# A change to a kernel

A Trainium2 kernel in Tile. Each change is traced through the code before it is run; then its result is given, and at the end why.

## The inputs

From the reference program:

~~~python
D_MODEL = 1024
BATCH = 1
SEQ = 2048
DEPTH = 1
CHUNK = 64
CONV_A_GROUPS = 8
CONV_A_GROUP_DIM = D_MODEL // 16
CONV_A_DIM = CONV_A_GROUPS * CONV_A_GROUP_DIM
CONV_A_WIDTH = 3
DN_HEADS = 4
DN_HEAD_DIM = D_MODEL // 8
DN_DIM = DN_HEADS * DN_HEAD_DIM
DN_CONV_WIDTH = 4
MIX_DIM = CONV_A_DIM + DN_DIM
IN_PROJ_DIM = 3 * CONV_A_DIM + 4 * DN_DIM + 2 * DN_HEADS
N_GROUPS = 4
EXPERTS_PER_GROUP = 8
N_EXPERTS = N_GROUPS * EXPERTS_PER_GROUP
TOP_K = 2
EXPERT_FF = D_MODEL // 2
MOE_BLOCK = 128
EPS = 1e-6
kernel_name = "hybrid_conv_deltanet_hmoe_block"
_drawn_inputs = setup_inputs
def setup_inputs(seed: int = 0) -> dict:
    key = jax.random.key(seed)
    ks = jax.random.split(key, 18)
    f32 = jnp.float32
    def normal(k, shape, scale):
        return jax.random.normal(k, shape, f32) * scale
    def gain(k, shape):
        return 1.0 + 0.05 * jax.random.normal(k, shape, f32)
    dt = jnp.exp(jax.random.uniform(ks[7], (DEPTH, DN_HEADS), f32, math.log(1e-3), math.log(1e-1)))
    return {
        "x": normal(ks[0], (BATCH, SEQ, D_MODEL), 1.0),
        "mix_norm_g": gain(ks[1], (DEPTH, D_MODEL)),
        "w_in": normal(ks[2], (DEPTH, D_MODEL, IN_PROJ_DIM), D_MODEL ** -0.5),
        "conv_a_w": normal(ks[3], (DEPTH, CONV_A_WIDTH, CONV_A_DIM), CONV_A_WIDTH ** -0.5),
        "conv_a_norm_g": gain(ks[4], (DEPTH, CONV_A_DIM)),
        "dn_conv_w": normal(ks[5], (DEPTH, DN_CONV_WIDTH, 3 * DN_DIM), DN_CONV_WIDTH ** -0.5),
        "dn_a_log": jnp.log(jax.random.uniform(ks[6], (DEPTH, DN_HEADS), f32, 1.0, 16.0)),
        "dn_dt_bias": dt + jnp.log(-jnp.expm1(-dt)),
        "dn_norm_g": gain(ks[8], (DEPTH, DN_HEAD_DIM)),
        "w_out": normal(ks[9], (DEPTH, MIX_DIM, D_MODEL), MIX_DIM ** -0.5),
        "ffn_norm_g": gain(ks[10], (DEPTH, D_MODEL)),
        "router_group_w": normal(ks[11], (DEPTH, D_MODEL, N_GROUPS), D_MODEL ** -0.5),
        "router_expert_w": normal(ks[12], (DEPTH, D_MODEL, N_EXPERTS), D_MODEL ** -0.5),
        "w_gate": normal(ks[13], (DEPTH, N_EXPERTS, D_MODEL, EXPERT_FF), D_MODEL ** -0.5),
        "w_up": normal(ks[14], (DEPTH, N_EXPERTS, D_MODEL, EXPERT_FF), D_MODEL ** -0.5),
        "w_down": normal(ks[15], (DEPTH, N_EXPERTS, EXPERT_FF, D_MODEL), EXPERT_FF ** -0.5),
        "final_norm_g": gain(ks[16], (D_MODEL,)),
    }
def setup_inputs(seed=0):
    import zlib
    import numpy as np
    out = dict(_drawn_inputs(seed))
    spreads = {}
    factors = {}
    for name, (base, spread) in spreads.items():
        noise = np.random.default_rng([zlib.crc32(name.encode()), seed]).standard_normal(out[name].shape)
        drawn = base * np.exp(spread * noise) if base else spread * noise
        out[name] = __import__('jax').numpy.asarray(drawn.astype(out[name].dtype))
    for name, factor in factors.items():
        out[name] = (out[name] * factor).astype(out[name].dtype)
    return out
~~~

## The kernel

This version passes the check below. Parts that the changes do not touch are left out, as marked.

~~~python
from contextlib import ExitStack, nullcontext
import concourse.bass as bass
import concourse.tile as tile
from concourse import mybir
from concourse.bass import ds
from concourse._compat import with_exitstack
F32 = mybir.dt.float32
F16 = mybir.dt.float16
BF16 = mybir.dt.bfloat16
I32 = mybir.dt.int32
AF = mybir.ActivationFunctionType
OP = mybir.AluOpType
AX = mybir.AxisListType.X
PSUM = bass.MemoryType.PSUM
DRAM = bass.MemoryType.DRAM
P = 128
S = 2048
D = 1024
KT = D // P
NT = S // P
NB = 4
TB = S // NB
CB = TB // P
H = 4
EPS = 1e-6
WS = 64.0
NE = 32
FF = 512
def bc(ap, shape):
    return ap.to_broadcast(shape)
@with_exitstack
def hybrid_block(ctx, tc, x, mix_g, w_in, ca_w, ca_g, dn_w, a_log, dt_bias, dn_g, w_out,
# ... lines 33 to 35 left out
    V, A, G, T = nc.vector, nc.scalar, nc.gpsimd, nc.tensor
    consts = ctx.enter_context(tc.tile_pool(name="consts", bufs=1))
    dram = ctx.enter_context(tc.tile_pool(name="dram", bufs=1, space=DRAM))
# ... lines 39 to 41 left out
    jmp = consts.tile([P, P], F32, name="jmp")
    G.iota(jmp, pattern=[[1, P]], base=0, channel_multiplier=-1, allow_small_or_imprecise_dtypes=True)
    id32 = consts.tile([P, P], F32, name="id32")
    V.tensor_scalar(id32, jmp, 0.0, None, op0=OP.is_equal)
    id16 = consts.tile([P, P], F16, name="id16")
    G.tensor_scalar(id16, jmp, 0.0, None, op0=OP.is_equal)
    eps = consts.tile([P, 1], F32, name="eps")
    V.memset(eps, EPS)
    eps2 = consts.tile([P, 1], F32, name="eps2")
    V.memset(eps2, P * EPS * EPS)
    pcol = consts.tile([P, 73], F32, name="pcol")
    gw = consts.tile([P, KT], F32, name="gw")
    ydr = dram.tile([2, KT, P, S], F16, name="ydr")
    def weave(*parts):
        live = [[b + (e - b) * 0.5 / n, (e - b) / n, g] for g, n, b, e in parts if n]
        while live:
            m = min(live, key=lambda o: o[0])
            if next(m[2], 0) == 0:
                live.remove(m)
            m[0] += m[1]
    def seq(*gs):
        for g in gs:
            yield from g
    def prio(g, n):
        while True:
            with tc.high_priority(n):
                z = next(g, 0)
            if z == 0:
                return
            yield z
    def split(hi, lo, src, scale, eng=None):
        A.activation(hi, src, AF.Copy, scale=scale)
        (eng or V).scalar_tensor_tensor(lo, src, scale, hi, op0=OP.mult, op1=OP.subtract)
    def rsqrt(dst, src, scale, add=eps):
        A.activation(dst, src, AF.Ln, bias=add, scale=scale)
        A.activation(dst, dst, AF.Exp, scale=-0.5)
    with ExitStack() as ph1:
        cp = ph1.enter_context(tc.tile_pool(name="cp", bufs=1))
        hTp = ph1.enter_context(tc.tile_pool(name="hTp", bufs=1))
        wstp = ph1.enter_context(tc.tile_pool(name="wstp", bufs=2))
        whlp = ph1.enter_context(tc.tile_pool(name="whlp", bufs=6))
        accp = ph1.enter_context(tc.tile_pool(name="accp", bufs=2, space=PSUM))
        ahalo = cp.tile([P, 2], F32, name="ahalo")
        hT = [hTp.tile([P, 2, KT, TB], F16, name=f"hT{b}") for b in range(NB)]
        w_in_v = w_in[0].rearrange("(k p) c -> p k c", p=P)
        wbs = cp.tile([P, KT, 8], F32, name="wbs")
        wba = cp.tile([P, KT, 2, 8], F16, name="wba")
        ea = cp.tile([P, H], F32, name="ea")
        def load_w(c0):
            return halve_w(fetch_w(c0))
        def fetch_w(c0):
            st = wstp.tile([P, KT, P], F32, name="wst")
            nc.sync.dma_start(st, w_in_v[:, :, c0:c0 + P])
            return st
        def halve_w(st):
            w = whlp.tile([P, 2, KT, P], F16, name="whl")
            split(w[:, 0], w[:, 1], st, WS)
            return w
        def project(w, b):
            acc = accp.tile([P, TB], F32, name="acc")
            n = 0
            for k in range(KT):
                for i, j in ((0, 0), (0, 1), (1, 0)):
                    T.matmul(acc, w[:, i, k, :], hT[b][:, j, k, :], start=(n == 0), stop=(n == 3 * KT - 1))
                    n += 1
                    if n % 4 == 0:
                        yield 1
            return acc
        def slices(g, n):
            for _ in range(n):
                if next(g, 0) == 0:
                    return
                yield 1
# ... lines 115 to 129 left out
        if True:
            one = dn.enter_context(tc.tile_pool(name="one", bufs=1))
            lng = dn.enter_context(tc.tile_pool(name="lng", bufs=2))
            two = dn.enter_context(tc.tile_pool(name="two", bufs=2))
            dp = dn.enter_context(tc.tile_pool(name="dp", bufs=3, space=PSUM))
            rp = dn.enter_context(tc.tile_pool(name="rp", bufs=2, space=PSUM))
            op = dn.enter_context(tc.tile_pool(name="op", bufs=1, space=PSUM))
            gmix = one.tile([P, D], F32, name="gmix")
            nc.scalar.dma_start(gmix, mix_g[0:1, :].to_broadcast([P, D]))
            PSPL, PPIN, GPIN = 0,0,1
            def pin(ins, on):
                if on:
                    tc.keep_in_program_order(ins)
            def load_x(b, c):
                pool, tag = ((two, "cv"), (two, "cv"), (two, "raw"), (two, "raw"))[c] if b == 0 else (wstp, "wst")
                xt = pool.tile([P, D], F32, name="xt", tag=tag)
                nc.sync.dma_start(xt, x2[b * TB + c * P:b * TB + (c + 1) * P, :])
                return xt
            def prep(b, xs=None):
                ss = two.tile([P, CB], F32, name="ss")
                for c in range(CB):
                    xt = xs[c] if xs else load_x(b, c)
                    pool, tag = (whlp, "whl") if b else (lng, "kq")
                    hh = pool.tile([P, 2, D], F16, name="hh", tag=tag)
# ... lines 154 to 159 left out
                    for i in range(2):
                        pt = dp.tile([P, KT, P], F16, name="d")
# ... lines 162 to 166 left out
            def gate_cols(b):
                pb = dp.tile([P, CB, 2, 8], F32, name="d")
# ... lines 169 to 173 left out
                t8 = two.tile([P, CB, 8], F32, name="t8")
                A.activation(t8, pb[:, :, 1, :], AF.Copy, scale=1.0 / WS)
                ba = two.tile([P, CB, 8], F32, name="ba")
                V.scalar_tensor_tensor(ba, pb[:, :, 0, :], 1.0 / WS, t8, op0=OP.mult, op1=OP.add)
                yield 1
                g = cp.tile([P, 5, CB, H], F32, name=f"gates{b}")
# ... lines 180 to 185 left out
                z = two.tile([P, 5, CB, H], F32, name="sp")
# ... lines 187 to 200 left out
                pg = dp.tile([P, CB, H], F32, name="d")
# ... lines 202 to 205 left out
                g3 = two.tile([P, 3, CB * H], BF16, name="g3")
# ... lines 207 to 212 left out
                pt = dp.tile([48, P], BF16, name="d")
                pin(T.transpose(pt, g3.rearrange("p a b -> p (a b)"), idb), b and GPIN)
                gr = cp.tile([48, P], BF16, name=f"grow{b}")
                V.tensor_copy(gr, pt)
                gates[b] = (beta, nbeta, nG, eG, gr)
            dscr = dram.tile([H, NB, 2, CB, 8, 16, 16], F32, name="dscr")
            state = {}
            rawprev = {}
            def stage1(h, b, ws, X):
                raw = two.tile([P, 3, TB + 3], F32, name="raw")
# ... lines 223 to 229 left out
                halo = two.tile([P, 3, 3], F32, name="halo")
# ... lines 231 to 233 left out
                zr = lng.tile([P, TB], F32, name="zr", bufs=3)
                A.activation(zr, acc, AF.Copy, scale=1.0 / WS)
                cv = two.tile([P, CB, 3, P], F32, name="cv")
# ... lines 237 to 239 left out
                    def tap(j):
                        return raw[:, i, j:j + TB].rearrange("p (c t) -> p c t", t=P)
# ... lines 242 to 245 left out
                sg = one.tile([P, CB, 4, P], F32, name="sg")
# ... lines 247 to 256 left out
            SVN = 8
            def stage2(h, b, X):
# ... lines 259 to 261 left out
                q2 = lng.tile([P, CB, P], F32, name="q2")
                A.activation(q2, qT, AF.Square, scale=P * EPS ** 0.5)
                pk = dp.tile([P, CB, P], F32, name="d")
                for c in range(CB):
                    T.transpose(pk[:, c], kT[:, c], id32)
                kn = two.tile([P, 6, CB], F32, name="kn")
                junk = one.tile([P, P], F32, name="junk")
# ... lines 269 to 277 left out
                pG = dp.tile([P, CB, P], F32, name="d")
# ... lines 279 to 282 left out
                eG = one.tile([P, CB, P], F32, name="eG")
                A.activation(eG, pG, AF.Exp)
                T.matmul(pG, idb, bc(mneg[:, None, :], [P, CB, P]), start=False, stop=True, skip_group_check=True)
                DT = one.tile([P, CB, P], F32, name="DT")
                for c in range(CB):
                    A.activation(DT[:, c], pG[:, c], AF.Exp, bias=kn[:, 3, c:c + 1])
                eL = lng.tile([P, CB], F32, name="eL")
                A.copy(eL, eG[:, :, P - 1])
                kq = lng.tile([P, CB, 2, P], F32, name="kq")
                G.tensor_tensor(kq, cv[:, :, 0:2], bc(eG[:, :, None, :], [P, CB, 2, P]), op=OP.mult)
                kd = lng.tile([P, CB, P], F32, name="kd")
                V.tensor_tensor(kd, pk, bc(DT[:, :, P - 1:P], [P, CB, P]), op=OP.mult)
                yield 1
                E = two.tile([P, CB, P], F32, name="E")
                it = lng.tile([P, CB, P], F32, name="it")
                for c2 in range(2):
                    pk = dp.tile([P, 2, 2, P], F32, name="d")
# ... lines 300 to 311 left out
                fs = two.tile([32, 16, 16], F32, name="fs")
                nc.sync.dma_start(fs, de.rearrange("c k j i -> (c k) j i"))
                pt = dp.tile([P, CB, P], F32, name="d")
                for c in range(CB):
                    T.transpose(pt[:, c], cv[:, c, 2, :], id32)
                vt = lng.tile([P, CB, P], F32, name="vt")
                V.tensor_tensor(vt, pt, bc(kn[:, 2, :, None], [P, CB, P]), op=OP.mult)
                yield 1
                Ts = two.tile([32, 16, 16], F32, name="Ts")
                G.tensor_copy(Ts, id16r)
                pr = one.tile([32, 256], F32, name="pr")
# ... lines 323 to 330 left out
                d2 = two.tile([P, CB, 16], F32, name="d2")
# ... lines 332 to 335 left out
            def stage3(h, b, X):
# ... lines 337 to 340 left out
                Tm = one.tile([P, CB, P], F32, name="Tm")
# ... lines 342 to 344 left out
                U = lng.tile([P, CB, P], F32, name="U")
                V.transpose(U.rearrange("p c t -> p (c t)"), Tm.rearrange("p c t -> p (c t)"))
                def part(a, q):
                    return a.rearrange("p (g q w) -> p g q w", q=2, w=16)[:, :, q]
                py = dp.tile([P, CB, P // 2], F32, name="d")
# ... lines 350 to 355 left out
                px = dp.tile([P, CB, P // 2], F32, name="d")
# ... lines 357 to 362 left out
                py = dp.tile([P, CB, 32], F32, name="d")
# ... lines 364 to 370 left out
                px = dp.tile([P, CB, 32], F32, name="d")
# ... lines 372 to 378 left out
                pt = dp.tile([h2, CB, h2], F32, name="d")
# ... lines 380 to 383 left out
                py = dp.tile([P, CB, h2], F32, name="d")
# ... lines 385 to 388 left out
                px = dp.tile([h2, CB, h2], F32, name="d")
# ... lines 390 to 393 left out
                pO = op.tile([P, CB, P], F32, name="o")
                for c in range(CB):
                    first = b == 0 and c == 0
                    xr = vt[:, c]
                    if not first:
                        St = state[h]
                        pw = rp.tile([P, P], F32, name="r")
                        T.matmul(pw, kq[:, c, 0], St, start=True, stop=True)
                        xr = two.tile([P, P], F32, name="xr")
                        V.tensor_tensor(xr, vt[:, c], pw, op=OP.subtract)
                        yield 1
                    pv = rp.tile([P, P], F32, name="r")
                    T.matmul(pv, U[:, c], xr, start=True, stop=True)
                    vn = two.tile([P, P], F32, name="vn")
                    V.tensor_scalar(vn, pv, kn[:, 4, c:c + 1], None, op0=OP.mult)
                    yield 1
                    if not (b == NB - 1 and c == CB - 1):
                        pS = rp.tile([P, P], F32, name="r")
                        T.matmul(pS, kd[:, c], vn, start=True, stop=True)
                        Sn = two.tile([P, P], F32, name="Sn")
# ... lines 414 to 422 left out
                osq = one.tile([P, TB], F32, name="osq")
# ... lines 424 to 427 left out
                pn = dp.tile([P, TB], F32, name="d")
# ... lines 429 to 433 left out
            def store_y(m, b, y, pool):
                yh = pool.tile([P, 2, TB], F16, name="yh")
                split(yh[:, 0], yh[:, 1], y, 1.0)
                for i in range(2):
                    nc.sync.dma_start(ydr[i, m, :, b * TB:(b + 1) * TB], yh[:, i])
# ... lines 439 to 443 left out
            def main1(i):
                h, b, X = units[i]
                yield from stage1(h, b, wcache[h], X)
            where = {"acs": (two, "acs"), "au": (two, "raw"), "acv": (one, "sg"), "osq": (one, "osq"), "yh": (one, "yh"),
                     "pn": (dp, "d")}
            def at(name, shape):
                pool, tag = where[name]
                kw = {"acs": {"bufs": 1}, "acs2": {"bufs": 2}}.get(tag, {})
                return pool.tile(shape, F32, name=name, tag=tag, **kw)
# ... lines 453 to 479 left out
            def load_ws(ws, cols):
                for c0 in cols:
                    ws.append(load_w(c0))
                    yield 1
            def cols_a(m):
                return [c0 + P * m for c0 in (1024, 0, 512)]
            def main2():
                for m in range(4):
                    nxt = load_ws(wcache.setdefault(H + m + 1, []), cols_a(m + 1) if m < 3 else ())
                    for b in range(NB):
                        yield from conv_a(m, b, wcache[H + m])
                        next(nxt, 0)
# ... lines 492 to 496 left out
            prow = cp.tile([73, P], F32, name="prow")
# ... lines 498 to 502 left out
            alog = cp.tile([P, H], F32, name="alog")
            nc.sync.dma_start(alog, a_log.to_broadcast([P, H]))
            dtb = cp.tile([P, H], F32, name="dtb")
            nc.sync.dma_start(dtb, dt_bias.to_broadcast([P, H]))
            nc.sync.dma_start(wbs, w_in_v[:, :, 7 * 512:7 * 512 + 8])
            acc0 = [accp.tile([P, TB], F32, name="acc") for _ in range(2)]
            p0 = prep(0, xs)
            ws = wcache[0] = []
            def tile0(c):
                cs = slice(c * P, (c + 1) * P)
                for acc, w in zip(acc0, ws[0:2]):
                    n = 0
                    for k in range(KT):
                        for i, j in ((0, 0), (0, 1), (1, 0)):
                            T.matmul(acc[:, cs], w[:, i, k, :], hT[0][:, j, k, cs], start=(n == 0),
                                     stop=(n == 3 * KT - 1))
                            n += 1
# ... lines 520 to 529 left out
            pc = dp.tile([P, 512], F32, name="d")
# ... lines 531 to 535 left out
            tri = cp.tile([P, P], F32, name="tri")
            V.tensor_scalar(tri, jmp, 0.0, None, op0=OP.is_ge)
            idb = cp.tile([P, P], BF16, name="idb")
            V.tensor_copy(idb, id32)
            mneg = cp.tile([P, P], BF16, name="mneg")
            V.tensor_scalar(mneg, jmp, 0.0, -1e30, op0=OP.is_lt, op1=OP.mult)
            omean = cp.tile([P, P], F32, name="omean")
            V.memset(omean, 1.0 / P)
            mtmp = one.tile([P, 7, P], F32, name="mtmp", tag="sg")
# ... lines 545 to 548 left out
            def blocks(k):
                V.tensor_scalar(sh[:, 0, :], pi, k, None, op0=OP.arith_shift_right)
                V.tensor_scalar(sh[:, 1, :], ji, k, None, op0=OP.arith_shift_right)
                V.tensor_copy(pf[:, 0:2, :], sh)
            lmask = []
            Yz = cp.tile([P, CB, P], F32, name="Yz")
# ... lines 555 to 559 left out
            lmask = cp.tile([P, P], F32, name="lmask")
            V.tensor_tensor(lmask, pf[:, 2, :], pf[:, 0, :], op=OP.mult)
            blocks(4)
            bd = cp.tile([P, 8], F32, name="bd")
            V.tensor_tensor(bd, pf[:, 0, 0:8], pf[:, 1, :].rearrange("p (b i) -> p b i", i=16)[:, :, 0], op=OP.is_equal)
            blocks(6)
            bones = cp.tile([P, P], F32, name="bones")
            V.tensor_tensor(bones, pf[:, 0, :], pf[:, 1, :], op=OP.is_equal)
            V.tensor_scalar(bones, bones, 1.0 / 64, None, op0=OP.mult)
            sel = cp.tile([48, 16], BF16, name="sel")
            V.tensor_tensor(sel, idb[0:48, 0:16], idb[0:48, 16:32], op=OP.add)
            V.tensor_tensor(sel, sel, idb[0:48, 32:48], op=OP.add)
            id16r = cp.tile([32, 16, 16], F32, name="id16r")
# ... lines 573 to 578 left out
            PREP = (12, 10, 10)
            GTN, GTP = 5, 1000
            PRP = 0
# ... lines 582 to 604 left out
            o1 = ctx.enter_context(tc.tile_pool(name="o1", bufs=2, side="right", reuse_waits="tile"))
            o2 = ctx.enter_context(tc.tile_pool(name="o2", bufs=2, side="right", reuse_waits="tile"))
            opj = ctx.enter_context(ExitStack())
            wop = opj.enter_context(tc.tile_pool(name="wop", bufs=1, side="right", reuse_waits="tile"))
            yp = opj.enter_context(tc.tile_pool(name="yp", bufs=2, side="right", reuse_waits="tile"))
            ap = ph1.enter_context(tc.tile_pool(name="ap", bufs=1, reuse_waits="tile"))
            app = ph1.enter_context(tc.tile_pool(name="app", bufs=2, space=PSUM, reuse_waits="tile"))
            where.update({n: (ap, n) for n in ("au", "acv", "osq", "yh")}, pn=(app, "pn"), acs=(ap, "acs2"))
            wo = wop.tile([P, 2, KT, D], F16, name="wo")
            w_out_v = w_out[0].rearrange("(k p) c -> p k c", p=P)
            def load_wo():
                for k in range(KT):
                    st = wstp.tile([P, D], F32, name="wst")
                    nc.sync.dma_start(st, w_out_v[:, k, :])
                    split(wo[:, 0, k], wo[:, 1, k], st, WS)
                    yield 1
# ... lines 621 to 625 left out
    if dbg.get("stop") == "y":
        return
    IO = bass.IndirectOffsetOnAxis
    SYNC = mybir.DependencyInfo(mybir.DependencyClass.Sync, mybir.DependencyReason.DATA)
    NSP = 3
    NST = 2
    C1 = P
    CAPS = [C1, C1, C1, 216, 188, 176, 172, 164, 160, 156, 152, 148, 148, 144, 144, 144, 140, 136, 136, 136,
            132, 132, 128, 128, 124, 124, 124, 120, 120, 120, 116, 112]
    NB2 = 2 * NE
    LAST = 3
    ACS = 4.0
    acc_d = dram.tile([S, D], F32, name="acc_d")
    h2_d = dram.tile([S, 2 * D], F16, name="h2_d")
    gt_d = dram.tile([S * NE, 1], F32, name="gt_d")
    rt = ctx.enter_context(tc.tile_pool(name="rt", bufs=1, reuse_waits="tile"))
    moe = ctx.enter_context(ExitStack())
    mw = moe.enter_context(tc.tile_pool(name="mw", bufs=2, reuse_waits="tile"))
    mst = moe.enter_context(tc.tile_pool(name="mst", bufs=5, reuse_waits="tile"))
    stages = [mst]
    psA = moe.enter_context(tc.tile_pool(name="psA", bufs=3, space=PSUM, reuse_waits="tile"))
    psT = moe.enter_context(tc.tile_pool(name="psT", bufs=2, space=PSUM, reuse_waits="tile"))
    psL = moe.enter_context(tc.tile_pool(name="psL", bufs=2, space=PSUM, reuse_waits="tile"))
    psB = moe.enter_context(tc.tile_pool(name="psB", bufs=1, space=PSUM, reuse_waits="tile"))
    W = {}
    lastw = [None]
    nstage = [0]
    def stage(pool=None):
        if pool is None:
            nstage[0] += 1
            pool = stages[nstage[0] % len(stages)]
        return pool.tile([P, D], F32, name="mst")
    def load_part(key, e, i):
        if i < 2:
            if i == 0:
                W[key, 0] = mw.tile([P, 2, KT, 2, FF], F16, name="wgu")
# ... lines 662 to 669 left out
        else:
            w = mw.tile([P, 2, FF // P, D], F16, name="wd")
# ... lines 672 to 678 left out
    def load_expert(key, e):
        for i in range(3):
            yield from load_part(key, e, i)
    OH = rt.tile([P, 2, NT, NE], F16, name="OH")
    Ms = rt.tile([P, NT + 1, NE], F16, name="Ms")
    V.memset(Ms[:, 0], 0.0)
    pos = rt.tile([P, 2, NT], F32, name="pos")
    tok = rt.tile([P, NT], F32, name="tok")
    G.iota(tok, pattern=[[P, NT]], base=-S, channel_multiplier=1, allow_small_or_imprecise_dtypes=True)
    trs = rt.tile([P, P], F16, name="trs")
    V.tensor_scalar(trs, jmp, 0.0, None, op0=OP.is_gt)
    on16 = rt.tile([P, P], F16, name="on16")
    V.memset(on16, 1.0)
    iot = rt.tile([P, max(CAPS)], F32, name="iot")
    G.iota(iot, pattern=[[1, max(CAPS)]], base=0, channel_multiplier=0, allow_small_or_imprecise_dtypes=True)
    mhalf = rt.tile([P, 4], F32, name="mhalf")
    V.memset(mhalf, -0.5)
    pcolf = rt.tile([P, 1], F32, name="pcolf")
    G.iota(pcolf, pattern=[[0, 1]], base=0, channel_multiplier=1, allow_small_or_imprecise_dtypes=True)
    caps = rt.tile([NE, NE], F32, name="caps")
    for r, c in enumerate(CAPS):
        if r == 0 or CAPS[r - 1] != c:
            G.memset(caps[:, r:], float(c))
    dn8 = rt.tile([P, 8], F32, name="dn8")
    V.tensor_scalar(dn8, iot[:, 0:8], -1.0, 16.0, op0=OP.mult, op1=OP.add)
    wrs = o1.tile([P, KT, 36], F32, name="wrs", tag="hx", bufs=1)
    nc.scalar.dma_start(wrs[:, :, 0:4], rg_w[0].rearrange("(k p) c -> p k c", p=P))
    nc.scalar.dma_start(wrs[:, :, 4:36], re_w[0].rearrange("(k p) c -> p k c", p=P))
    wr = rt.tile([P, KT, 2, 36], F16, name="wr")
    for k in range(KT):
        split(wr[:, k, 0, :], wr[:, k, 1, :], wrs[:, k], gw[:, k:k + 1])
    CM = max(CAPS)
    tabT = psB.tile([NE, CM], F32, name="tabT", tag="b")
    tabE = rt.tile([NE, CM], F16, name="tabE")
    tabG = rt.tile([P, NE, 2], I32, name="tabG")
    tabS = rt.tile([P, NE, 2], I32, name="tabS")
    gix = rt.tile([P, NE, 2], I32, name="gix")
    gfx = rt.tile([P, NE, 2], F32, name="gfx")
    selT = rt.tile([NE, NST], F16, name="selT")
    sbig = rt.tile([P, NE], F32, name="sbig")
    sidf = rt.tile([P, NSP], F32, name="sidf")
    sid = rt.tile([1, NSP], I32, name="sid")
    def latest(*es):
        es = [e.engine for e in es or (A, V)]
        found = {}
        for i in reversed(nc.cur_bb.bb.instructions):
            if i.engine in es:
                found.setdefault(i.engine, i)
                if len(found) == len(es):
                    return list(found.values())
    def first_of(oh, val, shape, n):
        V.scalar_tensor_tensor(oh, val, 0.0, bc(dn8[:, None, 0:n] if len(shape) == 3 else dn8[:, 0:n], shape),
                               op0=OP.is_ge, op1=OP.mult)
        m = o2.tile([P, CB, 1], F32, name="fm")
        V.tensor_reduce(m, oh, axis=AX, op=OP.max)
        V.tensor_tensor(oh, oh, bc(m, shape), op=OP.is_equal)
    def route(b):
        ts = slice(b * CB, (b + 1) * CB)
        sh4, sh8, sh32 = [P, CB, 4], [P, CB, 8], [P, CB, 4, 8]
        gl = o2.tile(sh4, F32, name="gl")
        m = o2.tile([P, 6, CB, 1], F32, name="rm")
        L = logits[b]
        V.tensor_reduce(m[:, 0], L[:, :, 0:4], axis=AX, op=OP.max)
        V.tensor_tensor(gl, L[:, :, 0:4], bc(m[:, 0], sh4), op=OP.subtract)
        goh = o2.tile(sh4, F32, name="goh")
# ... lines 744 to 747 left out
        el = o2.tile(sh32, F32, name="el", bufs=1)
        V.tensor_tensor(el, L[:, :, 4:36].rearrange("p t (g e) -> p t g e", g=4), bc(goh[:, :, :, None], sh32),
                        op=OP.mult)
        s8 = o2.tile([P, 3, CB, 8], F32, name="s8")
# ... lines 752 to 765 left out
        M = o2.tile([P, CB, NE], F16, name="M")
        V.tensor_tensor(M, OH[:, 0, ts], OH[:, 1, ts], op=OP.add)
        pp = psL.tile([P, CB, NE], F32, name="pl")
# ... lines 769 to 774 left out
        pq = o2.tile([P, 2, CB, NE], F16, name="pq", bufs=1)
# ... lines 776 to 778 left out
        oht = o2.tile([P, 2, CB, NE], F16, name="oht")
        V.tensor_tensor(oht, OH[:, :, ts], bc(tok[:, None, ts, None], [P, 2, CB, NE]), op=OP.mult)
        Aoh = [o2.tile([P, CB, CM], F16, name="Aoh") for _ in range(2)]
        def table(k, w):
            V.tensor_tensor(Aoh[k][:, :, w], bc(iot[:, None, w], [P, CB, w.stop - w.start]),
                            bc(pos[:, k, ts, None], [P, CB, w.stop - w.start]), op=OP.is_equal)
            for c in range(CB):
                T.matmul(tabT[:, w], oht[:, k, c], Aoh[k][:, c, w], start=(b == 0 and k == 0 and c == 0),
                         stop=(b == NB - 1 and k == 1 and c == CB - 1), skip_group_check=True)
# ... lines 788 to 791 left out
        if b == NB - 1:
            V.tensor_copy(tabE[:, 0:C1], tabT[:, 0:C1])
            p0 = psL.tile([P, NST], F32, name="pl")
# ... lines 795 to 808 left out
        gt = o2.tile([P, 2, CB, NE], F32, name="gt", bufs=1)
# ... lines 810 to 818 left out
    def pick():
        pc = psL.tile([P, NE], F32, name="pl")
        T.matmul(pc, on16, Ms[:, 2 * CB], start=True, stop=True)
        kp = o2.tile([P, NE], F32, name="kp", bufs=1)
        V.scalar_tensor_tensor(kp, pc, -float(NE), iot[:, 0:NE], op0=OP.mult, op1=OP.subtract)
        m = o2.tile([P, 1], F32, name="km")
        sel = o2.tile([P, NE], F32, name="sel", bufs=1)
        for e in range(NSP):
            V.tensor_reduce(m, kp, axis=AX, op=OP.max)
            V.tensor_scalar(sel, kp, m, None, op0=OP.is_equal)
            V.scalar_tensor_tensor(kp, sel, -1e6, kp, op0=OP.mult, op1=OP.add)
            jk = o2.tile([P, NE], F32, name="jk32", bufs=1)
# ... lines 831 to 836 left out
        V.tensor_copy(sid, sidf[0:1])
        V.tensor_tensor(selT, bc(pcolf[0:NE], [NE, NST]), sidf[0:NE, 0:NST], op=OP.is_equal)
        yield 1
    def entries(w, r, i, src, end, ids):
        V.tensor_scalar(tabS[0:w, r, i], src, float(S), None, op0=OP.add)
        V.tensor_scalar(gfx[0:w, r, i], src, float(S), float(end - 1), op0=OP.add, op1=OP.min)
        V.tensor_copy(tabG[0:w, r, i], gfx[0:w, r, i])
        V.scalar_tensor_tensor(gix[0:w, r, i], gfx[0:w, r, i], float(NE), ids, op0=OP.mult, op1=OP.add)
    tiles = {}
    logits = {}
    ybs = {}
    def load_yb(t):
        yb = yp.tile([P, 2, KT, 2 * P], F16, name="yb")
        for i in range(2):
            nc.sync.dma_start(yb[:, i], ydr[i, :, :, t * P:(t + 2) * P].rearrange("k p t -> p k t"))
        ybs[t] = ybs[t + 1] = yb
    def load_x(t):
        x1 = o1.tile([P, D], F32, name="x1")
        nc.sync.dma_start(x1, x2[t * P:(t + 1) * P, :])
        tiles[t] = [x1]
    def tile_a(t):
# ... lines 858 to 860 left out
        for n in range(2):
            po = psA.tile([P, FF], F32, name="a")
# ... lines 863 to 872 left out
            if n == 0:
                hh = o1.tile([P, 2, D], F16, name="hh")
                tiles[t].append(hh)
                ss = o2.tile([P, 2], F32, name="ss2")
# ... lines 877 to 891 left out
    def tile_b(t):
        hh = tiles.pop(t)[1]
        hx = o1.tile([P, 2, KT, P], F16, name="hx", bufs=1)
        for i in range(2):
            pt = psT.tile([P, KT, P], F16, name="t")
# ... lines 897 to 903 left out
        pl = psL.tile([P, 2, 36], F32, name="pl")
# ... lines 905 to 907 left out
        lt = o2.tile([P, 36], F32, name="lt")
        A.activation(lt, pl[:, 1], AF.Copy, scale=1.0 / WS)
        if t % CB == 0:
            logits[t // CB] = o2.tile([P, CB, 36], F32, name="L")
        V.scalar_tensor_tensor(logits[t // CB][:, t % CB], pl[:, 0], 1.0 / WS, lt, op0=OP.mult, op1=OP.add)
        yield 1
    class Job:
        def __init__(self, key, chunks):
            self.key, self.chunks = key, chunks
            self.n = sum(c[3] for c in chunks)
            self.base = None
    def gather(J, pool, tag, end=S):
        J.xr, J.gs = [], []
        for ix, gx, sx, cw in J.chunks:
            xr = pool.tile([P, 2, KT, P], F16, name="xr", tag=tag)
            G.indirect_dma_start(out=xr[0:cw].rearrange("p a k c -> p (a k c)"), out_offset=None, in_=h2_d[0:end, :],
                                      in_offset=IO(ap=ix, axis=0))
            J.xr.append(xr)
        for ix, gx, sx, cw in J.chunks:
            g = o2.tile([P, 1], F32, name="gs", bufs=6)
            G.indirect_dma_start(out=g[0:cw], out_offset=None, in_=gt_d[0:end * NE, :], in_offset=IO(ap=gx, axis=0))
            J.gs.append(g)
        yield 1
    def turn(J):
        J.xT = m2.tile([P, 2, KT, CM], F16, name="xT")
        off = 0
        for xr, (ix, gx, sx, cw) in zip(J.xr, J.chunks):
            for i in range(2):
                px = psT.tile([P, KT, P], F16, name="t")
                for k in range(KT):
                    T.transpose(px[:, k, 0:cw], xr[0:cw, i, k, :], id16[0:cw, 0:cw])
                V.tensor_copy(J.xT[:, i, :, off:off + cw], px[:, :, 0:cw])
                yield 1
            off += cw
    def gate_up(J):
        n, xT = J.n, J.xT
        J.ac = m2.tile([P, 2, FF // P, CM], F16, name="ac")
        for f in range(FF // P):
            pg = psA.tile([P, 2, 256], F32, name="a")
# ... lines 947 to 956 left out
            sl = m2.tile([P, CM], F32, name="sl")
# ... lines 958 to 960 left out
    def add(J):
        sc = []
        for yo, (ix, gx, sx, cw) in zip(J.yo, J.chunks):
            st = G.indirect_dma_start(out=acc_d, out_offset=IO(ap=sx, axis=0), in_=yo[0:cw], in_offset=None,
                                      bounds_check=S - 1, oob_is_err=False, compute_op=OP.add)
            for o in sc:
                tc.declare_no_dep(st.ins, o.ins, reason="other tokens of the same expert")
            sc.append(st)
        return sc
    sums = []
    def added(J):
        sums[:] = add(J)
        yield 1
    def down(J):
        n, ac, wd = J.n, J.ac, W[J.key, 2]
        J.yo = J.base or [o1.tile([P, D], F32, name="yo", tag="x1") for _ in J.chunks]
        if len(J.chunks) == 1:
            for q in range(2):
                py = psL.tile([P, FF], F32, name="pl")
                z = 0
                for k in range(FF // P):
                    for i, j in ((0, 0), (0, 1), (1, 0)):
# ... lines 983 to 985 left out
                        if z % 6 == 0:
                            yield 1
                yq = J.yo[0][0:n, q * FF:(q + 1) * FF]
                if J.base:
                    V.scalar_tensor_tensor(yq, py[0:n], J.gs[0][0:n], yq, op0=OP.mult, op1=OP.add)
                else:
                    A.activation(yq, py[0:n], AF.Copy, scale=J.gs[0][0:n])
        else:
            yts = []
            def back(d2):
                q = d2 // 2
                if d2 % 2 == 0:
                    J.py = [psL.tile([P, FF], F32, name="pl") for _ in J.chunks]
# ... lines 999 to 1007 left out
            for d2 in range(4):
                pg = psA.tile([P, 2, 256], F32, name="a")
# ... lines 1010 to 1018 left out
                yt = m2.tile([P, 2, CM], F32, name="yt", bufs=2)
# ... lines 1020 to 1025 left out
    RP, HT = 8, 10
    load_yb(0)
    load_x(0)
    def load_picked():
        for e in range(NST):
            yield from load_expert(e, nc.sync.value_load(sid[0:1, e:e + 1], min_val=0, max_val=NE - 1))
# ... lines 1032 to 1051 left out
    m2 = moe.enter_context(tc.tile_pool(name="m2", bufs=2, side="right", reuse_waits="tile"))
    mst2 = moe.enter_context(tc.tile_pool(name="mst2", bufs=5, side="right", reuse_waits="tile"))
    stages[:] = [mst, mst2]
    key = rt.tile([P, 4, NE], F32, name="key")
    cnt, ky, nov, oend = (key[:, i] for i in range(4))
    rank2 = rt.tile([P, 3, NE], F32, name="rank2")
    capE, eidf, last = (rank2[:, i] for i in range(3))
    bix = rt.tile([P, NT], I32, name="bix")
    eid = rt.tile([1, NE], I32, name="eid")
    ecol = rt.tile([NE, 1], F16, name="ecol")
    V.tensor_copy(ecol, pcolf[0:NE])
    ohr = rt.tile([NE, NE], F16, name="ohr")
    nblk = rt.tile([1, 1], I32, name="nblk")
    ov_d = dram.tile([P, NB2, 4], I32, name="ov_d")
    def ranks():
        pc = psL.tile([P, NE], F32, name="pl")
# ... lines 1068 to 1070 left out
        V.scalar_tensor_tensor(ky, cnt, float(NE), ky, op0=OP.mult, op1=OP.add)
        V.tensor_tensor(ky, ky, sbig, op=OP.max)
        yield 1
        sc32 = rt.tile([NE, NE], F32, name="sc32")
        rc = rt.tile([NE, 3], F32, name="rc")
# ... lines 1076 to 1078 left out
        V.scalar_tensor_tensor(sc32, ohr, 1.0, caps, op0=OP.mult, op1=OP.mult, accum_out=rc[:, 2:3])
        cc16 = rt.tile([NE, 2], F16, name="cc16")
        V.tensor_copy(cc16[:, 0:1], rc[:, 2:3])
        V.tensor_scalar(cc16[:, 1:2], rc[:, 1:2], float(NE - LAST), None, op0=OP.is_ge)
        pe = psL.tile([P, 3, NE], F32, name="pl")
# ... lines 1084 to 1089 left out
    def places():
        dyn = slice(NST, NE)
        for i, w in ((0, P), (1, CM - P)):
            pt = psL.tile([P, NE], F32, name="pl")
            T.matmul(pt[0:w], tabE[:, i * P:i * P + w], ohr, start=True, stop=True)
            entries(w, dyn, i, pt[0:w, dyn], S, eidf[0:w, dyn])
            yield 1
    def others():
        pq = o1.tile([P, 2, NT, NE], F32, name="pq2", tag="hx", bufs=1)
        V.tensor_tensor(pq, OH, bc(last[:, None, None, :], [P, 2, NT, NE]), op=OP.mult)
        yield 1
        m = o2.tile([P, 2, NT], F32, name="om", bufs=1)
        V.tensor_reduce(m, pq, axis=AX, op=OP.add)
        yield 1
        V.tensor_tensor(m[:, 0], m[:, 0], m[:, 1], op=OP.add)
        V.tensor_scalar(m[:, 0], m[:, 0], float(S), float(S), op0=OP.mult, op1=OP.add)
        V.tensor_tensor(bix, m[:, 0], tok, op=OP.add)
        yield 1
    def overflows():
        V.tensor_tensor(nov, cnt, capE, op=OP.subtract)
        V.tensor_scalar(nov, nov, 0.0, float(P - 1), op0=OP.max, op1=OP.add)
        ni = rt.tile([P, NE], I32, name="ni")
        V.tensor_copy(ni, nov)
        V.tensor_scalar(ni, ni, 7, None, op0=OP.arith_shift_right)
# ... lines 1114 to 1116 left out
        sft = rt.tile([P, NE], F32, name="sft")
# ... lines 1118 to 1122 left out
        V.tensor_tensor(nov, oend, nov, op=OP.subtract)
        yield 1
    def overflow():
        tk = o2.tile([P, 5, 2, NT], F32, name="tk", bufs=1)
        rk, cp_, tmp, hi, val = (tk[:, i] for i in range(5))
        vi = o2.tile([P, 2, NT], I32, name="vi", bufs=1)
# ... lines 1129 to 1133 left out
        V.tensor_tensor(val, pos, cp_, op=OP.is_ge)
        V.tensor_tensor(val, val, bc(tok[:, None, :], [P, 2, NT]), op=OP.mult)
        V.tensor_tensor(hi, pos, cp_, op=OP.subtract)
        V.tensor_scalar(hi, hi, 0.0, None, op0=OP.max)
        V.tensor_copy(vi, hi)
        V.tensor_scalar(vi, vi, 7, None, op0=OP.arith_shift_right)
        V.tensor_copy(tmp, vi)
        V.scalar_tensor_tensor(hi, tmp, -float(P), hi, op0=OP.mult, op1=OP.add)
        V.tensor_tensor(rk, rk, tmp, op=OP.add)
        pt = psB.tile([P, NB2], F32, name="tab2", tag="b")
        for k in range(2):
            for b in range(NB):
                ts = slice(b * CB, (b + 1) * CB)
                Ao = o2.tile([P, CB, P], F16, name="Ao", tag="Aoh")
                V.tensor_tensor(Ao, bc(iot[:, None, 0:P], [P, CB, P]), bc(hi[:, k, ts, None], [P, CB, P]),
                                op=OP.is_equal)
                Bf = o2.tile([P, CB, NB2], F16, name="Bf", tag="oht")
# ... lines 1151 to 1156 left out
        oex = o2.tile([P, NB2], F32, name="oex", bufs=1)
# ... lines 1158 to 1163 left out
        ovt = mst.tile([P, NB2, 4], I32, name="ovt", tag="mst")
        V.tensor_scalar(ovt[:, :, 0], pt, float(S), None, op0=OP.add)
        ovf = o2.tile([P, NB2], F32, name="ovf", bufs=1)
        V.tensor_scalar(ovf, pt, float(S), float(S - 1), op0=OP.add, op1=OP.min)
        V.tensor_copy(ovt[:, :, 1], ovf)
        V.scalar_tensor_tensor(ovt[:, :, 2], ovf, float(NE), oex, op0=OP.mult, op1=OP.add)
        V.tensor_copy(ovt[:, :, 3], oex)
        nc.gpsimd.dma_start(ov_d, ovt)
    GU, DN = 17, 9
    early = [Job(e, [(tabG[0:C1, e, 0:1], gix[0:C1, e, 0:1], tabS[0:C1, e, 0:1], C1)]) for e in range(NST)]
    order = []
    lo_, hi_ = NST, NE - LAST
# ... lines 1176 to 1183 left out
    for r in order:
        ch = []
        for i, cw in enumerate((min(CAPS[r], P), CAPS[r] - P)):
            if cw > 0:
                ch.append((tabG[0:cw, r, i:i + 1], gix[0:cw, r, i:i + 1], tabS[0:cw, r, i:i + 1], cw))
        jobs.append(Job(r, ch))
    def fetch(J):
        yield from gather(J, o1, "hh")
    def drain(*gs):
        for g in gs:
            for _ in g:
                pass
    AHEAD = 8
    LP, WE = 0, 0.6
    GT = 4
    NPL = NT - GT
    loads, stores, adds, outs, gathers = [], [], [], [], []
    def apart(st, others):
        for o in others:
            tc.declare_no_dep(st.ins, o.ins, reason="rows of other tokens")
    def square(x, s, n=P):
        jk = m2.tile([P, D], F16, name="jk", tag="yt")
        A.activation(jk[0:n], x, AF.Square, accum_out=s)
    def root(s):
        V.tensor_scalar(s, s, 1.0 / D, EPS, op0=OP.mult, op1=OP.add)
        G.tensor_tensor(s, s, mhalf[0:s.shape[0], 0:s.shape[1]], op=OP.pow)
    def gain(x, s, n=P, dst=None):
        V.scalar_tensor_tensor(x if dst is None else dst, x, s, gfin[0:n], op0=OP.mult, op1=OP.mult)
    xs = {}
    def load(t):
        st = G.indirect_dma_start(out=xs[t], out_offset=None, in_=acc_d, in_offset=IO(ap=bix[:, t:t + 1], axis=0),
                                  bounds_check=S - 1, oob_is_err=False)
        apart(st, adds)
        for o in sums:
            tc.add_manual_dep(st.ins, o.ins.name, SYNC, reason="the sums of the experts before")
        loads.append(st)
    def load_early():
        for t in range(AHEAD):
            xs[t] = stage()
            load(t)
            yield 1
    def load_late():
        w = mw.tile([P, NT - AHEAD, D], F32, name="xw", tag="wgu")
        with tc.issue_after(gathers[0]):
            for t in range(AHEAD, NT):
                xs[t] = w[:, t - AHEAD]
                load(t)
    def norm_all():
        for t0 in range(0, NT, GT):
            s = o2.tile([P, GT], F32, name="ss4")
# ... lines 1234 to 1237 left out
            for i in range(GT):
                t = t0 + i
                gain(xs[t], s[:, i:i + 1])
                if t < NPL:
                    st = nc.sync.dma_start(out2[t * P:(t + 1) * P, :], xs[t])
                    if t == GT:
                        tc.add_manual_dep(st.ins, adds[-1].ins.name, SYNC, reason="the scatter goes first")
                else:
                    st = G.indirect_dma_start(out=out2, out_offset=IO(ap=bix[:, t:t + 1], axis=0), in_=xs[t],
                                              in_offset=None, bounds_check=S - 1, oob_is_err=False)
                    apart(st, outs + stores)
                    stores.append(st)
                yield 1
    def rows_of(ix, cw, xf):
        gathers[:] = [G.indirect_dma_start(out=xf[0:cw], out_offset=None, in_=acc_d, in_offset=IO(ap=ix, axis=0)).ins]
        return xf[0:cw]
    def norm_rows(x, dst=None):
        n = x.shape[0]
        s = o2.tile([P, 1], F32, name="ss1", bufs=4)[0:n]
        square(x, s, n)
        root(s)
        gain(x, s, n, dst)
    def store_rows(x, sx, more=True):
        st = G.indirect_dma_start(out=out2, out_offset=IO(ap=sx, axis=0), in_=x, in_offset=None,
                                  bounds_check=S - 1, oob_is_err=False)
        if more:
            apart(st, stores)
            outs.append(st)
    def finish(J):
        if J.base:
            ix, gx, sx, cw = J.chunks[0]
            st = G.indirect_dma_start(out=acc_d, out_offset=IO(ap=sx, axis=0), in_=J.base[0][0:cw], in_offset=None,
                                      bounds_check=S - 1, oob_is_err=False)
        else:
            st = add(J)[0]
        apart(st, loads)
        adds.append(st)
        yield 1
    def behind(g, ins):
        while True:
            with ExitStack() as held:
                for i in ins:
                    held.enter_context(tc.issue_after(i))
                z = next(g, 0)
            if z == 0:
                return
            yield z
    eids = {}
    def part(j, i):
        if j < NST or j >= len(jobs):
            return
        r = jobs[j].key
        if i == 0:
            src = sid if r < NSP else eid
            with tc.issue_after(lastw[0]):
                eids[r] = nc.sync.value_load(src[0:1, r:r + 1], min_val=0, max_val=NE - 1)
        dp_ = LP if j == len(jobs) - 1 else 0
        tc.cur_priority += dp_
# ... lines 1296 to 1300 left out
    PT, PG, PW = 200, 200, 0
# ... lines 1302 to 1307 left out
    LAG, LA, LB = (1,), 0.05, 0.5
    late, marks = [], []
    for j, J in enumerate(jobs):
# ... lines 1311 to 1326 left out
        if left == LAST:
            gfin = o1.tile([P, D], F32, name="gfin", tag="hx", bufs=1)
# ... lines 1329 to 1332 left out
        elif left == 1:
            J.base = [rows_of(J.chunks[0][0], J.n, stage())]
            ends = [(rows_of(L.chunks[0][0], L.n, o1.tile([P, D], F32, name="end", tag="hh")), L.chunks[0][2])
                    for L in jobs[-LAST:-1]]
# ... lines 1337 to 1355 left out
    end = stage()[0:J.n]
    def rest():
        for x, sx in ends:
            norm_rows(x)
        yield from slices(na, 2 * GT)
        norm_rows(J.base[0][0:J.n], end)
        yield from slices(na, 2 * GT)
        for x, sx in ends + [(end, J.chunks[0][2])]:
            store_rows(x, sx)
    drain(behind(rest(), marks[-1]))
    nb_ = nc.values_load(nblk[0:1, 0:1], min_val=0, max_val=NB2)
    with tc.For_i(0, nb_, 1) as i:
        overflow()
        ox = o2.tile([P, 4], I32, name="ox")
        nc.sync.dma_start(ox, ov_d[:, ds(i, 1), :].rearrange("p b q -> p (b q)"))
        e = nc.sync.value_load(ox[0:1, 3:4], min_val=0, max_val=NE - 1)
        J = Job("o", [(ox[:, 1:2], ox[:, 2:3], ox[:, 0:1], P)])
        drain(fetch(J), load_expert("o", e), turn(J), gate_up(J), down(J))
        add(J)
        x = rows_of(ox[:, 1:2], P, stage())
        norm_rows(x)
        store_rows(x, ox[:, 0:1], False)
_INS = ['x', 'mix_norm_g', 'w_in', 'conv_a_w', 'conv_a_norm_g', 'dn_conv_w', 'dn_a_log', 'dn_dt_bias', 'dn_norm_g',
        'w_out', 'ffn_norm_g', 'router_group_w', 'router_expert_w', 'w_gate', 'w_up', 'w_down', 'final_norm_g']
def kernel(**inputs):
# ... lines 1381 to 1387 left out
    for name in _INS:
        a = _np.ascontiguousarray(inputs[name])
        arrays[f"in_{name}_dram"] = a
        args.append(nc.dram_tensor(f"in_{name}_dram", a.shape, _mybir.dt.from_np(a.dtype), kind="ExternalInput").ap())
    args.append(nc.dram_tensor("out_0_dram", (1, S, D), F32, kind="ExternalOutput").ap())
# ... lines 1393 to 1397 left out
~~~

## The check

Each version is built for the chip and then run in the instruction-level simulator with its race detector on. The run must end, and the outputs must be finite and agree with the reference within bounds. A version can fail by a data race, a semaphore race, a deadlock, NaN or inf, wrong values, a read of memory that it has not written, or a refusal by the build. The simulator fills memory that was never written with NaN and refuses most reads of bytes that still belong to an earlier tile. Tile gives a tile its slot at its first write; tiles of one tag take their slots in the order in which the code first writes them, while other ready work may be reordered; a deadlock over slots is found when the kernel is built.

## Change 1, to the kernel above

~~~diff
--- before.py
+++ after.py
@@ -630,8 +630,8 @@
     NSP = 3
     NST = 2
     C1 = P
-    CAPS = [C1, C1, C1, 216, 188, 176, 172, 164, 160, 156, 152, 148, 148, 144, 144, 144, 140, 136, 136, 136,
-            132, 132, 128, 128, 124, 124, 124, 120, 120, 120, 116, 112]
+    CAPS = [C1, C1, C1, 160, 150, 176, 172, 164, 160, 156, 152, 148, 148, 144, 144, 144, 140, 136, 136, 136,
+            132, 132, 128, 128, 124, 90, 124, 120, 80, 120, 80, 80]
     NB2 = 2 * NE
     LAST = 3
     ACS = 4.0
@@ -699,6 +699,12 @@
     for r, c in enumerate(CAPS):
         if r == 0 or CAPS[r - 1] != c:
             G.memset(caps[:, r:], float(c))
+    past = rt.tile([P, NE, 2], F32, name="past")
+    for r, c in enumerate(CAPS):
+        if r == 0 or CAPS[r - 1] != c:
+            for i in range(2):
+                G.memset(past[:, r:, i], float(c - i * P))
+    V.tensor_scalar(past, past, pcolf, 2.0 * S, op0=OP.is_le, op1=OP.mult)
     dn8 = rt.tile([P, 8], F32, name="dn8")
     V.tensor_scalar(dn8, iot[:, 0:8], -1.0, 16.0, op0=OP.mult, op1=OP.add)
     wrs = o1.tile([P, KT, 36], F32, name="wrs", tag="hx", bufs=1)
@@ -838,7 +844,7 @@
         V.tensor_tensor(selT, bc(pcolf[0:NE], [NE, NST]), sidf[0:NE, 0:NST], op=OP.is_equal)
         yield 1
     def entries(w, r, i, src, end, ids):
-        V.tensor_scalar(tabS[0:w, r, i], src, float(S), None, op0=OP.add)
+        V.scalar_tensor_tensor(tabS[0:w, r, i], src, float(S), past[0:w, r, i], op0=OP.add, op1=OP.add)
         V.tensor_scalar(gfx[0:w, r, i], src, float(S), float(end - 1), op0=OP.add, op1=OP.min)
         V.tensor_copy(tabG[0:w, r, i], gfx[0:w, r, i])
         V.scalar_tensor_tensor(gix[0:w, r, i], gfx[0:w, r, i], float(NE), ids, op0=OP.mult, op1=OP.add)
@@ -916,14 +922,18 @@
             self.key, self.chunks = key, chunks
             self.n = sum(c[3] for c in chunks)
             self.base = None
+    def even(n):
+        return -(-n // 16) * 16
     def gather(J, pool, tag, end=S):
         J.xr, J.gs = [], []
         for ix, gx, sx, cw in J.chunks:
+            cw = even(cw)
             xr = pool.tile([P, 2, KT, P], F16, name="xr", tag=tag)
             G.indirect_dma_start(out=xr[0:cw].rearrange("p a k c -> p (a k c)"), out_offset=None, in_=h2_d[0:end, :],
                                       in_offset=IO(ap=ix, axis=0))
             J.xr.append(xr)
         for ix, gx, sx, cw in J.chunks:
+            cw = even(cw)
             g = o2.tile([P, 1], F32, name="gs", bufs=6)
             G.indirect_dma_start(out=g[0:cw], out_offset=None, in_=gt_d[0:end * NE, :], in_offset=IO(ap=gx, axis=0))
             J.gs.append(g)
@@ -961,7 +971,7 @@
     def add(J):
         sc = []
         for yo, (ix, gx, sx, cw) in zip(J.yo, J.chunks):
-            st = G.indirect_dma_start(out=acc_d, out_offset=IO(ap=sx, axis=0), in_=yo[0:cw], in_offset=None,
+            st = G.indirect_dma_start(out=acc_d, out_offset=IO(ap=sx, axis=0), in_=yo[0:even(cw)], in_offset=None,
                                       bounds_check=S - 1, oob_is_err=False, compute_op=OP.add)
             for o in sc:
                 tc.declare_no_dep(st.ins, o.ins, reason="other tokens of the same expert")
@@ -1185,7 +1195,7 @@
         ch = []
         for i, cw in enumerate((min(CAPS[r], P), CAPS[r] - P)):
             if cw > 0:
-                ch.append((tabG[0:cw, r, i:i + 1], gix[0:cw, r, i:i + 1], tabS[0:cw, r, i:i + 1], cw))
+                ch.append((tabG[0:even(cw), r, i:i + 1], gix[0:even(cw), r, i:i + 1], tabS[0:even(cw), r, i:i + 1], cw))
         jobs.append(Job(r, ch))
     def fetch(J):
         yield from gather(J, o1, "hh")
@@ -1249,6 +1259,7 @@
                     stores.append(st)
                 yield 1
     def rows_of(ix, cw, xf):
+        cw = even(cw)
         gathers[:] = [G.indirect_dma_start(out=xf[0:cw], out_offset=None, in_=acc_d, in_offset=IO(ap=ix, axis=0)).ins]
         return xf[0:cw]
     def norm_rows(x, dst=None):
@@ -1266,7 +1277,7 @@
     def finish(J):
         if J.base:
             ix, gx, sx, cw = J.chunks[0]
-            st = G.indirect_dma_start(out=acc_d, out_offset=IO(ap=sx, axis=0), in_=J.base[0][0:cw], in_offset=None,
+            st = G.indirect_dma_start(out=acc_d, out_offset=IO(ap=sx, axis=0), in_=J.base[0][0:even(cw)], in_offset=None,
                                       bounds_check=S - 1, oob_is_err=False)
         else:
             st = add(J)[0]
@@ -1353,12 +1364,12 @@
         weave(*parts)
         if left in (LAST, 1):
             marks.append(latest())
-    end = stage()[0:J.n]
+    end = stage()[0:even(J.n)]
     def rest():
         for x, sx in ends:
             norm_rows(x)
         yield from slices(na, 2 * GT)
-        norm_rows(J.base[0][0:J.n], end)
+        norm_rows(J.base[0], end)
         yield from slices(na, 2 * GT)
         for x, sx in ends + [(end, J.chunks[0][2])]:
             store_rows(x, sx)
~~~

### Trace

1. Hunks in order.
 - `CAPS`: new per-rank capacities. Maximum 216 becomes 176, and the list is no longer falling. `CM`, `iot`, `Aoh`, `xT`, `ac`, `tabT` and the chunk widths depend on it.
 - `past`: new F32 tile [P, NE, 2] in `rt`, filled by GpSimd memsets and rewritten by one Vector op that reads `pcolf`.
 - `entries`: the scatter index `tabS` gains `past`.
 - `even(n)`: rounds up to 16. `gather` widens the `xr` and `gs` rows.
 - `add`: the source becomes `yo[0:even(cw)]`.
 - Job construction: the index slices widen to `even(cw)`, and the fourth field stays `cw`.
 - `rows_of`, `finish`, `end` and `norm_rows(J.base[0], end)`: widened rows.

2. `CAPS` with real numbers. The entries still number 32: 3 + 17 on the first line, 12 on the second. `CM` = 176. The second chunk of rank 5 is 48 rows, of rank 6 is 44, of rank 4 is 22, of rank 3 is 32. Single-chunk ranks are 2 (128), 22 and 23 (128), 24 (124), 25 (90), 26 (124), 27 (120), 28 (80), 29 (120), 30 and 31 (80). The `caps` memset loop writes from `r:` at every change, so a rising value such as 150 to 176 is also set properly. The float16 copy in `cc16` holds each integer exactly. Closed by `if r == 0 or CAPS[r - 1] != c`.

3. Is `iot` still wide enough? Visible uses are `iot[:, 0:8]`, `[:, 0:NE]`, `[:, None, 0:P]` and windows of the table up to `CM`. All are within 176. The windows on lines 788 to 791 are left out.

4. `past`. `pcolf` is written by `G.iota(pcolf, ...)` above the new lines. The memsets write c and c - 128 for every rank. Then `is_le` against the partition number gives 1 when c - i*128 <= p, times 4096. Rank 25, chunk 0: p = 89 gives 90 <= 89, false, 0; p = 90 gives 4096. Rank 5, chunk 1: 48 <= p. Rank 3, chunk 1: 32 <= p. The operands are an F32 SBUF tensor and an F32 `[P, 1]` scalar, both from partition 0, legal for Vector. The in-place write uses the same pattern for source and destination, so no shifted overlap arises. Growth is 256 bytes per partition while several tiles shrink by 40 columns, so space needs no sum.

5. `entries`. `src` is a PSUM operand in `places`, `past` an SBUF one, so only one tensor input comes from PSUM, which the Trainium skill on PSUM requires of a Vector instruction. Shapes: `past[0:w, r, i]` is indexed exactly like `tabS[0:w, r, i]`. A real token t gives t + 4096 past the cap, and an empty row gives 6144. Both exceed `bounds_check=S - 1` = 2047, so the scatter drops them. The later overflow loop handles the same tokens once. No double addition follows.

6. Are the index rows written up to the rounded width? `places` writes chunk 0 over 128 rows and chunk 1 over `CM - P` = 48 rows. Widest reads: even(48) = 48, even(44) = 48, even(36) = 48, even(4) = 16, even(124) = 128. All lie within what `for i, w in ((0, P), (1, CM - P))` writes. `tabG` is clamped to `end - 1`, so the gathers stay inside `h2_d`, `gt_d` and `acc_d`.

7. `gather`. `xr[0:even(cw)]` and `gs[0:even(cw)]` are tiles of 128 partitions, so the widened writes fit. `turn` reads only `xr[0:cw, ...]` and the single-chunk branch of `down` only `J.gs[0][0:n]`; both are subsets of the rows gathered.

8. `add`: who writes the rows that the widened scatter reads? In `Job`, `self.n = sum(c[3] for c in chunks)` and `c[3]` is the unrounded `cw`. Take rank 24: n = 124, one chunk, and no base, since only the last job gets one. `down` creates `yo` with tag "x1" and takes the branch `len(J.chunks) == 1`. Each half is written by `A.activation(yq, py[0:n], ...)` with `yq = J.yo[0][0:n, q * FF:(q + 1) * FF]`. For q = 0 and q = 1 this covers partitions 0 to 123, all 1024 columns. `add` then takes `in_=yo[0:even(cw)]` = `yo[0:128]`. Partitions 124 to 127 are in no write of this tile.

9. Could the left-out lines 983 to 985 write them? They sit inside the `for i, j` loop of the matmul, whose target can only be PSUM for TensorE, so they cannot fill SBUF rows of `yo`. Nothing between `J.yo = J.base or [...]` and `add` in printed code memsets the tile. Rank 25 repeats it with rows 90 to 95, rank 26 with 124 to 127, rank 27 and rank 29 with 120 to 127.

10. Do dropped indices make the source read harmless? The destination values stay right, since step 5 sends those rows out of bounds. The descriptor source still names `yo[0:128]`, and the operand of the instruction is the whole slice. Tag "x1" has two slots, whose bytes were last owned by earlier `x1` or `yo` tiles. Those rows therefore hold another tile's bytes, which the simulator refuses to let a reader have. A counter-case is `load(t)`, whose gather skips out-of-bounds rows that `gain` then reads. There the instruction's output slice names all of `xs[t]`, so a write of that tile does cover the rows. Here no write instruction names rows 124 to 127 at all. The remaining doubt is whether the check skips source rows whose index is out of range.

11. Two-chunk jobs. Rank 4 scatters `yo[0:32]` of a second chunk of 22 rows. The writes are in lines 999 to 1007 and 1020 to 1025, left out, so no claim is made. If they write `0:cw`, the same fault is met there too.

12. `rows_of`, `ends` and the last job. Assuming rank order at the tail (lines 1176 to 1183 are left out), the last job has n = 80, even(80) = 80. `J.base[0]` is `xf[0:80]`, and `finish` and `end` take 80 rows too. Rank 29 gathers 128 rows with an index slice of 128, and `norm_rows` and `store_rows` use the same width. Those rows are all written by the gather. Rows 120 to 127 have store indices out of bounds. No fault here.

13. Ordering. The `declare_no_dep` claims concern real tokens of distinct chunks or experts. The added rows are dropped on the write side, so the claims keep their meaning. Added gather reads of `acc_d` keep ordinary tracking in `rows_of`.

14. Weighing. Index arithmetic, capacities and table widths hold. The widened scatter source is not matched by a wider write of `yo`. This is independent of schedule: ranks 24 to 27 meet it always, possibly rank 4 too. The forecast is a refused read of stale bytes in the indirect scatter of `add`, ahead of any comparison of values.

Verdict before the run: it reads memory that it has not written, or goes out of bounds (chance of passing: 24 in 100).

### Result

The version read memory that it had not written, or went out of bounds.

~~~text
RuntimeError: Attempt to read data for sbuf tensor yo_13285 (id: 1163) accessed memory that's potentially conflicting with
  - yo_12804 (line 986, id: 1133)
~~~

## Trying a fix

Step 8 found it: the widened `add` reads unwritten padding rows of `yo_13285`; they still belong to `yo_12804`, allocated at line 986 (`J.yo = ...`). Those rows need a write before both `down` branches' results; partial quadrants start at multiples of 32, sparing `J.base`.

~~~diff
--- before.py
+++ after.py
@@ -982,4 +982,10 @@
         sums[:] = add(J)
         yield 1
+    def pad(J):
+        if J.base:
+            return
+        for yo, (ix, gx, sx, cw) in zip(J.yo, J.chunks):
+            if even(cw) > cw:
+                V.memset(yo[cw // 32 * 32:even(cw)], 0.0)
     def down(J):
         n, ac, wd = J.n, J.ac, W[J.key, 2]
@@ -996,4 +1002,6 @@
                         if z % 6 == 0:
                             yield 1
+                if q == 0:
+                    pad(J)
                 yq = J.yo[0][0:n, q * FF:(q + 1) * FF]
                 if J.base:
@@ -1004,4 +1012,6 @@
             yts = []
             def back(d2):
+                if d2 == 0:
+                    pad(J)
                 q = d2 // 2
                 if d2 % 2 == 0:
~~~

Every padding row of a fresh `yo` now gets zero before its real rows are written, and its scatter index stays out of bounds. No new space is taken. The memset covers at most 32 partitions, so 90 gives 64 to 95 and 124 gives 96 to 127. The risks are the earlier first write of a second chunk in the two `x1` slots, the left-out writes in `back`, and a fault hidden behind this one; they look smaller than the repair. Chance of passing: 77 in 100.

The patched version passed the check.

The patched version passed, though not run on a chip: with padding rows zeroed, the widened scatter reads only bytes that its own tile owns. The patch cures the fault and keeps the rounded scatter, at the price of extra Vector memsets and an earlier first write of a second chunk. The zeros are in rows whose scatter indices are out of bounds, so they are not meant to reach `acc_d`: they give the scatter's source rows a write and change no intended result. The memset in `back` rests on left-out writes, and neither of the two calls of `pad` was tried alone. The scatter of `J.base` needs none, since `rows_of` fills its rounded rows.

## Why change 1 failed

The deciding rule comes from the stated check: most reads of bytes that still belong to an earlier tile are refused, this scatter's source read among them. Before the change, `in_=yo[0:cw]` protected the scatter, since for a single chunk its rows are the `0:n` that `down` writes.

On a chip the stale rows would likely change nothing. `past` adds 4096 to their indices, above `bounds_check=S - 1`, and `oob_is_err=False` drops them. How the descriptors treat dropped rows is not run.

The trace in hindsight. The forecast was right, and steps 8 and 10 decided it. The result settles step 10's doubt: out-of-range indices do not exempt source rows from the check.

Step 2 is false in "Single-chunk ranks are 2 (128), 22 and 23 (128)": ranks 0 and 1 are also single-chunk, at 128.

Step 11 rested on left-out lines. The patched version passes with padding in both branches, but that does not show whether the two-chunk branch would have failed, nor which rank did. Step 12 assumed the job order, and step 5's remark on the overflow loop rests partly on left-out lines.

To carry over. When a change widens the part of a tile that an instruction reads, check that the writes of that same tile cover all of it. For an indirect scatter, pushing the extra rows' indices out of bounds does not excuse the read in this simulator.
